# A change to a kernel

A Trainium2 kernel in Tile. Each change is traced through the code before it is run; then its result is given, and at the end why.

## The inputs

From the reference program:

~~~python
D_MODEL = 2048
BATCH = 1
SEQ = 256
DEPTH = 2
N_MIXERS = 2
N_MLSTM = (DEPTH + 1) // 2
N_GDN = DEPTH // 2
CHUNK = 64
EPS = 1e-6
ML_H = 4
ML_DV = D_MODEL // ML_H
ML_DQK = ML_DV // 2
GATE_SOFTCAP = 15.0
GK_H = 16
GV_H = 32
GD_K = 128
GD_V = 128
CONV_K = 4
MEM_LEN = 256
XA_H = 4
XA_DH = 128
D_FF = 4 * D_MODEL
ML_SPLITS = np.cumsum([ML_H * ML_DQK, ML_H * ML_DQK, ML_H * ML_DV, ML_H * ML_DV, ML_H]).tolist()
ML_IN = 2 * ML_H * ML_DQK + 2 * ML_H * ML_DV + 2 * ML_H
GDN_QKV = 2 * GK_H * GD_K + GV_H * GD_V
GDN_SPLITS = np.cumsum([GDN_QKV, GV_H * GD_V, GV_H]).tolist()
GDN_IN = GDN_QKV + GV_H * GD_V + 2 * GV_H
kernel_name = "hybrid_mlstm_gdn_memxattn_sandwich"
_drawn_inputs = setup_inputs
def setup_inputs(seed: int = 0) -> dict:
    key = jax.random.key(seed)
    ks = jax.random.split(key, 24)
    f32 = jnp.float32
    def nrm(k, shape, fan_in):
        return jax.random.normal(k, shape, f32) * (fan_in ** -0.5)
    def gain(k, shape):
        return 1.0 + 0.02 * jax.random.normal(k, shape, f32)
    dt = jnp.exp(jax.random.uniform(ks[20], (N_GDN, GV_H), f32) * (math.log(0.1) - math.log(0.001)) + math.log(0.001))
    return {
        "x": jax.random.normal(ks[0], (BATCH, SEQ, D_MODEL), f32),
        "mem": jax.random.normal(ks[1], (BATCH, MEM_LEN, D_MODEL), f32),
        "norm_g": gain(ks[2], (DEPTH, 6, D_MODEL)),
        "mem_norm_g": gain(ks[3], (D_MODEL,)),
        "w_mem_kv": nrm(ks[4], (D_MODEL, 2 * XA_H * XA_DH), D_MODEL),
        "w_xq": nrm(ks[5], (DEPTH, D_MODEL, XA_H * XA_DH), D_MODEL),
        "w_xo": nrm(ks[6], (DEPTH, XA_H * XA_DH, D_MODEL), XA_H * XA_DH),
        "w_up": nrm(ks[7], (DEPTH, D_MODEL, D_FF), D_MODEL),
        "w_down": nrm(ks[8], (DEPTH, D_FF, D_MODEL), D_FF),
        "mlstm_w_in": nrm(ks[9], (N_MLSTM, D_MODEL, ML_IN), D_MODEL),
        "mlstm_b_gates": jnp.concatenate([0.1 * jax.random.normal(ks[10], (N_MLSTM, ML_H), f32),
                                          3.0 + 3.0 * jax.random.uniform(ks[11], (N_MLSTM, ML_H), f32)], axis=-1),
        "mlstm_head_g": gain(ks[12], (N_MLSTM, ML_H * ML_DV)),
        "mlstm_w_out": nrm(ks[13], (N_MLSTM, ML_H * ML_DV, D_MODEL), ML_H * ML_DV),
        "gdn_w_in": nrm(ks[14], (N_GDN, D_MODEL, GDN_IN), D_MODEL),
        "gdn_conv_w": nrm(ks[15], (N_GDN, CONV_K, GDN_QKV), CONV_K),
        "gdn_a_log": jnp.log(jax.random.uniform(ks[16], (N_GDN, GV_H), f32, 1.0, 16.0)),
        "gdn_dt_bias": dt + jnp.log(-jnp.expm1(-dt)),
        "gdn_norm_g": gain(ks[17], (N_GDN, GD_V)),
        "gdn_w_out": nrm(ks[18], (N_GDN, GV_H * GD_V, D_MODEL), GV_H * GD_V),
    }
def setup_inputs(seed=0):
    import zlib
    import numpy as np
    out = dict(_drawn_inputs(seed))
    spreads = {}
    factors = {}
    for name, (base, spread) in spreads.items():
        noise = np.random.default_rng([zlib.crc32(name.encode()), seed]).standard_normal(out[name].shape)
        drawn = base * np.exp(spread * noise) if base else spread * noise
        out[name] = __import__('jax').numpy.asarray(drawn.astype(out[name].dtype))
    for name, factor in factors.items():
        out[name] = (out[name] * factor).astype(out[name].dtype)
    return out
~~~

## The kernel

This version passes the check below. Parts that the changes do not touch are left out, as marked.

~~~python
from contextlib import ExitStack
import concourse.bass as bass
from concourse import mybir
from concourse.masks import make_identity
from concourse._compat import with_exitstack
F32 = mybir.dt.float32
F32R = mybir.dt.float32r
AF = mybir.ActivationFunctionType
ALU = mybir.AluOpType
AX = mybir.AxisListType
PSUM = bass.MemoryType.PSUM
P = 128
T = 256
D = 2048
KB = D // P
UK = 4
UN = 512
# ... lines 18 to 20 left out
GV_H, GK_H = 32, 16
# ... lines 22 to 31 left out
class Weights:
# ... lines 33 to 38 left out
        self.first, self.n_pair, self.more, self.halves, self.last = 0, 0, None, 0, None
# ... lines 40 to 45 left out
    def add_pair(self, key, w, k0, n0, parts, whole):
        src = w[k0 : k0 + 2 * P, n0 : n0 + 2 * UN]
        self.plan += [(key, src, (part, whole)) for part in parts]
    def after(self, load):
        if self.last:
            self.tc.add_manual_dep(load.ins, self.last.ins.name, mybir.DependencyInfo(
                mybir.DependencyClass.NoSync, mybir.DependencyReason.DATA), reason="issue order")
        self.last = load
# ... lines 54 to 98 left out
    def begin(self, place=None):
# ... lines 100 to 102 left out
        key, src, part = self.plan[self.done]
# ... lines 104 to 120 left out
        for k0 in range(0, kb, hb):
# ... lines 122 to 128 left out
            def split(follow=None, k0=k0, raw=raw):
# ... lines 130 to 133 left out
                if kb == KB and n < P:
                    h_, l_ = ht[:, k0 : k0 + hb, 0:n], ht[:, k0 : k0 + hb, n : 2 * n]
# ... lines 136 to 145 left out
                h_, l_ = ht[:, k0 : k0 + hb, :n], lt[:, k0 : k0 + hb, :n]
# ... lines 147 to 165 left out
def trunk(ctx: ExitStack, tc, x, mem, norm_g, mem_norm_g, w_mem_kv, w_xq, w_xo, w_up, w_down,
# ... lines 167 to 169 left out
    V, S, G, PE = nc.vector, nc.scalar, nc.gpsimd, nc.tensor
# ... lines 171 to 173 left out
    acts = ctx.enter_context(tc.tile_pool(name="acts", bufs=1))
    tmp = ctx.enter_context(tc.tile_pool(name="tmp", bufs=2))
# ... lines 176 to 228 left out
        G.affine_select(out=m, in_=m, compare_op=op, fill=0.0, base=0, pattern=[[mult, P]], channel_multiplier=-mult)
# ... lines 230 to 233 left out
    def behind(ins, *others):
        for o in others:
            tc.add_manual_dep(ins.ins, o.ins.name, mybir.DependencyInfo(
                mybir.DependencyClass.NoSync, mybir.DependencyReason.DATA), reason="issue order")
# ... lines 238 to 250 left out
    def psum(name):
        return ps.tile([P, 512], F32, tag="ps", bufs=3, name=name)
    def acc(name):
        return ps.tile([P, 512], F32, tag="acc", bufs=5, name=name)
    def t256(name, bufs=4):
        return tmp.tile([P, T], F32, tag="t256", bufs=bufs, name=name)
# ... lines 257 to 275 left out
                junk = tmp.tile([P, 512], F32, tag="pair", bufs=3, name="junk")
# ... lines 277 to 287 left out
    def split_into(dst, src, scale=None):
# ... lines 289 to 302 left out
        for i, s_ in enumerate(parts):
# ... lines 304 to 310 left out
        S.activation(dst, src, AF.Sqrt, bias=bias, scale=scale)
        V.reciprocal(dst, dst)
    def spread(dst, col0, col1, other=None):
# ... lines 314 to 326 left out
    def prod_feat(key, srcs, n_fb, evac, wide=True, before=None, lead=None, apart=None, begun=None, slot=None):
        nk = len(srcs)
        by_token = lambda ap, t: ap.rearrange("p (h t x) -> p h t x", h=2, t=2)[:, :, t, :]
        for c0 in range(0, n_fb, 4):
            nf = min(4, n_fb - c0)
            accs, k, last_t = None, 0, first_m if begun else None
            if lead and c0 == 0:
                accs = [acc(f"{key}{f}") for f in range(nf)]
                units = [ws.take(key, 1) for _ in range(2)]
                for t in range(2):
                    for i, (hi, lo, kb, n) in enumerate(units):
                        for j in (0, 2, 1, 3):
                            s_ = srcs[i * UK + j]
# ... lines 340 to 348 left out
            while k < nk:
# ... lines 350 to 371 left out
                for f, j in order:
                    a, kk = accs[f], k + j
                    wh, wl = hi[j][:, f * P : f * P + fw], lo[j][:, f * P : f * P + fw]
                    if wide:
# ... lines 376 to 381 left out
                        m = PE.matmul(a[:fw, T:], wl, srcs[kk][:, 0:T], start=False, stop=(kk == nk - 1),
                                      skip_group_check=True)
# ... lines 384 to 393 left out
    def prod_tall(key, srcs, n_fb, evac, ahead=None, then=None, wide=False, slot=None):
        for f in range(n_fb):
            hi, lo, nk, n = ws.take(key, ahead)
            a = acc(f"{key}{f}")
            for k in range(nk):
                if wide:
                    PE.matmul(a, hi[k], srcs[k][:, :], start=(k == 0), stop=False, skip_group_check=True)
                    m = PE.matmul(a[:, T:], lo[k], srcs[k][:, 0:T], start=False, stop=(k == nk - 1),
                                  skip_group_check=True)
# ... lines 403 to 430 left out
    def prod_tok(key, srcs, n_ch, evac, after=None, post=None, start=None, free=None, split=False, slot=None):
# ... lines 432 to 434 left out
        def fetch(i):
            c, k = steps[i]
            if k == 0:
                if start:
                    start(c)
                for t in range(2):
                    accs[c, t] = acc(f"{key}{c}_{t}")
            units[i] = ws.take(key, 2 if i == 0 and nk == UK else None)
# ... lines 443 to 461 left out
        for p_ in pairs:
            last = p_[-1] == len(steps) - 1
# ... lines 464 to 513 left out
    class Chunk:
        def __init__(self, c):
            self.c = c
        def __getitem__(self, at):
            p, t, s_ = at
# ... lines 519 to 554 left out
    class Post:
# ... lines 556 to 563 left out
        def load_gain(self, ch):
# ... lines 565 to 568 left out
            src = norm_g[self.l : self.l + 1, self.s, ch * 512 : (ch + 1) * 512]
# ... lines 570 to 593 left out
                    self.y3[t] = tmp.tile([P, 512], F32, tag="pair", bufs=3, name="y3")
# ... lines 595 to 620 left out
        def half(self, ch, t):
# ... lines 622 to 624 left out
            for i in (0, 2, 1, 3):
# ... lines 626 to 628 left out
                g_, d, s_ = gain(*self.nxt, kb), self.h[kb], banks[i // 2][:, i % 2 * P : (i % 2 + 1) * P]
# ... lines 630 to 700 left out
    first = []
# ... lines 702 to 729 left out
    last = []
# ... lines 731 to 761 left out
    prod_feat("k_m", mh, XA_H, lambda f, a: join(a, "km", dst=kmT[:, f, :]), begun=next_chunk)
# ... lines 763 to 775 left out
    def h_forms(h):
        j = len(forms)
        full = tmp.tile([P, 2, T], F32, tag="pair", bufs=3, name="full")
# ... lines 779 to 781 left out
        s_ = tmp.tile([P, 4, P], F32, tag="gain", name="ssum")
        if j < 4:
            hl = acts.tile([P, 2, 4, P], F32R, tag=f"y{j}", name=f"s{j}")
            h_, l_ = hl[:, 0], hl[:, 1]
        else:
            h_, l_ = (acts.tile([P, 4, P], F32R, tag=f"u{2 * j + i}", name=f"s{j}_{i}") for i in range(2))
        V.tensor_tensor(s_[:, 0], a21, a22, ALU.add)
        V.tensor_tensor(s_[:, 2], a11, a21, ALU.subtract)
        V.tensor_tensor(s_[:, 1], s_[:, 0], a11, ALU.subtract)
        V.tensor_tensor(s_[:, 3], a12, s_[:, 1], ALU.subtract)
        S.copy(h_, s_)
        V.tensor_tensor(l_, s_, h_, ALU.subtract)
        forms.append((h_, l_))
# ... lines 795 to 806 left out
    V.tensor_tensor(kmT, kmT, rm_b[:, None, :].to_broadcast([P, XA_H, T]), ALU.mult)
# ... lines 808 to 812 left out
    def x_rest(c):
        if todo:
            k, t = todo.pop(0)
            xrms.add(xk[k][:, t, :], t, k)
    def mlstm(sc, h, rms, before):
        rs = Scales(rms.rstd, "ml")
        qk = [acts.tile([P, 2, T], F32, tag=f"u{f}", name=f"qk{f}") for f in range(8)]
        def ev_qk(f, s_, a):
            d, h_ = qk[f][:, s_, :], t256("h_qk")
            with tc.high_priority(offset=URGENT):
                S.copy(d, a[:, 0:T])
                S.copy(h_, a[:, T:])
            return nc.gpsimd.dma_start(d, h_, accum_op=ALU.add)
        vs = {}
        def keep_v(g, banks, part):
            if part == 0:
                vs.update((2 * g + i, sc.tile([P, 2, 512], F32, tag="v", bufs=4, name="v")) for i in range(2))
                vs["m"] = [tmp.tile([P, 512], F32, tag="pair", bufs=3, name=f"m{i}") for i in (1, 6, 7)]
            (c11, c21), (c12, c22) = ([vs[2 * g + i][:, t, :] for t in range(2)] for i in range(2))
            m1, m6, m7 = vs["m"]
            to = (m1, c11, c12, c22, m6, m7, c21)
            for i in ((0, 1, 2), (3, 4, 5, 6))[part]:
                vs["last"] = S.activation(to[i], banks[i], AF.Copy, scale=-1.0 if i == 6 else 1.0)
# ... lines 836 to 843 left out
        form = lambda i, j: tuple(s_[:, i, :] for s_ in forms[j])
# ... lines 845 to 853 left out
        p_ = raw_gates.pop()(end_q)
# ... lines 855 to 857 left out
        S.activation(th, gz, AF.Tanh, scale=1.0 / CAP)
# ... lines 859 to 867 left out
        for f in range(4, KB):
            hi, lo, nk, _ = ws.take("qk")
            a = psum("qk")
            for k in range(nk):
                PE.matmul(a, hi[k], h[k][:, :], start=(k == 0), stop=False, skip_group_check=True)
            for k in range(nk):
                PE.matmul(a[:, T:], lo[k], h[k][:, 0:T], start=False, stop=(k == nk - 1), skip_group_check=True)
            joined = ev_qk(f % 8, f // 8, a)
            for _ in range(1 if f < 11 else 2):
                if rest:
                    d, a = rest.pop(0)
                    behind(nc.gpsimd.dma_start(d, a, accum_op=ALU.add), joined)
            for g, j, part in v_after[f]:
                if (j, part) == (0, 0):
                    banks = [acc(f"m{i}") for i in range(5)] + [psum(f"m{i}") for i in range(5, 7)]
# ... lines 883 to 901 left out
        def mm(*a, **kw):
            behind(PE.matmul(*a, **kw), at[0])
        def sums_of(hd):
            l0, l1 = ls[hd] = t256("l0"), sc.tile([P, P], F32, tag="l1", name="l1")
# ... lines 906 to 908 left out
        def decay(hd):
            (l0, l1), ep = ls.pop(hd), psum("ep")
            mm(ep[:, 0:P], tri_gt, l0[:, 0:P], start=True, stop=False, skip_group_check=True)
            mm(ep[:, P : 2 * P], tri_gt, l1, start=False, stop=False, skip_group_check=True)
            mm(ep[:, 2 * P : 3 * P], tri_gt, l0[:, P:], start=False, stop=False, skip_group_check=True)
            mm(ep[:, 2 * P : 3 * P], ones, l1, start=False, stop=True, skip_group_check=True)
# ... lines 915 to 919 left out
        def scores(hd):
            sp, dm = psum("sp"), dms.pop(hd)
            for blk, st, tt in ((0, 0, 0), (1, 1, 1), (2, 0, 1)):
                for f in range(2):
                    mm(sp[:, blk * P : (blk + 1) * P], qk[hd * 2 + f][:, 1, st * P : (st + 1) * P],
                       qk[hd * 2 + f][:, 0, tt * P : (tt + 1) * P], start=(blk == 0 and f == 0),
                       stop=(f == 1), skip_group_check=True)
# ... lines 927 to 930 left out
        def denom(hd):
            dp = psum("dp")
            for t, blks in ((0, (0,)), (1, (2, 1))):
                for i, b in enumerate(blks):
                    mm(dp[:, 2 * t : 2 * t + 2], pm[hd][:, b, :], ones[:, 0:2], start=(i == 0), stop=(i == len(blks) - 1))
# ... lines 936 to 943 left out
        def scale_v(hd):
            for t in range(2):
                v = vs[hd][:, t, :]
                behind(S.activation(v, v, AF.Copy, scale=rs.tok[:, t : t + 1]), vs["last"])
        def values(hd, f0):
            if f0 == 0:
                sums[hd] = sc.tile([P, T], F32, tag="hs", name="hs")
            for f in (f0, f0 + 1):
                v, c, np_ = vs[hd], f * P, psum("np")
                mm(np_[:, 0:T], v[:, 0, c : c + P], pm[hd][:, 0:3:2, :], start=True, stop=False, skip_group_check=True)
                mm(np_[:, P:T], v[:, 1, c : c + P], pm[hd][:, 1, :], start=False, stop=True, skip_group_check=True)
                S.copy(num[hd][:, f, :], np_[:, 0:T])
                add_square(sums[hd], num[hd][:, f, :], f == 0, V)
        def norm(hd):
            cb = sums[hd, "cb"] = sc.tile([P, 2], F32, tag="cb", name="cb")
            rd_ = rds.pop(hd)
            V.tensor_tensor(cb, token_sums([sums.pop(hd)], "hs", at[0]), rd_, ALU.mult)
# ... lines 961 to 963 left out
        def scale_num(hd):
            cb, cp = sums.pop((hd, "cb")), psum("cp")
# ... lines 966 to 996 left out
    def cross(sc, l, lead):
# ... lines 998 to 1009 left out
        def ev_q(f, b):
            qT = sc.tile([P, T], F32, tag="xq", name="xq")
            join(b, "xq", dst=qT)
            sp = psum("xs")
# ... lines 1014 to 1032 left out
        def attend(f):
            tp = psum("xt")
# ... lines 1035 to 1038 left out
            S.copy(prT, tp.rearrange("p (m t) -> p m t", m=2))
            op = psum("xop")
# ... lines 1041 to 1045 left out
        for halves, others in ((lead.units[1][1:], soft[0]), (ws.begin(), done[1])):
            for half in halves:
                for ins, other in zip(half(), others):
                    behind(ins, other)
# ... lines 1050 to 1052 left out
        def held(a, v):
            behind(a, split_a)
            behind(v, split_v)
# ... lines 1056 to 1062 left out
    class Half:
# ... lines 1064 to 1067 left out
        def evac(self, f, b):
            if f % 4 == 0:
                self.full = self.mp.tile([P, 4, T], F32, tag="u32", bufs=2, name="u32")
            full, h_ = self.full[:, f % 4, :], t256("h_up")
            with tc.high_priority(offset=URGENT):
                S.copy(full, b.t[:, 0:T])
                self.copied = a = S.copy(h_, b.t[:, T:])
# ... lines 1075 to 1083 left out
        def flush(cls, other=None, n=FK):
            now, cls.late = cls.late[:n], cls.late[n:]
            for half, f, all_ in now:
                full = all_[:, f % 4, :]
                a = S.activation(full, full, AF.Relu)
                if other:
                    behind(a, other)
# ... lines 1091 to 1094 left out
        def combos(self, half, all_):
            a = all_.rearrange("p (j i) (t x) -> p j i t x", j=2, t=2)
            (a11, a21), (a12, a22) = ([a[:, :, i, t, :] for t in range(2)] for i in range(2))
            s_ = self.mp.tile([P, 4, 2, P], F32, tag="ssum", name="ssum")
            i = (1, 0, 1, 2, 0, 1, 2, 0, 1, 2, 0, 1, 0, 1)[self.made]
            h_, l_ = (acts.tile([P, 4, 2, P], F32R, tag=f"y{2 + n}", name=f"s{n}") if i == 2 else
                      self.mp.tile([P, 4, 2, P], F32R, tag=f"s{n}{i}", name=f"s{n}") for n in range(2))
            Half.made += 1
            V.tensor_tensor(s_[:, 0], a21, a22, ALU.add)
            V.tensor_tensor(s_[:, 2], a11, a21, ALU.subtract)
            V.tensor_tensor(s_[:, 1], s_[:, 0], a11, ALU.subtract)
            V.tensor_tensor(s_[:, 3], a12, s_[:, 1], ALU.subtract)
            S.copy(h_, s_)
            V.tensor_tensor(l_, s_, h_, ALU.subtract)
            self.forms.append((h_, l_))
        def form(self, i, j):
            h_, l_ = self.forms[j // 2]
            return h_[:, i, j % 2, :], l_[:, i, j % 2, :]
# ... lines 1113 to 1115 left out
    def mlp(l, lead):
        mp_stack = ExitStack()
        mp = ws.tsum = mp_stack.enter_context(tc.tile_pool(name="mp", bufs=1))
# ... lines 1119 to 1121 left out
        prod_feat("up", h, FK, cur.evac, lead=lead)
# ... lines 1123 to 1127 left out
        def send(count, after=None, copied=None):
            for i, n, st in pending[:count]:
                if copied:
                    behind(S.copy(st[:1, 0, 0:1], st[:1, 0, 0:1]), copied)
                known = [k in written for k in range(i, i + n)]
                written.update(range(i, i + n))
                for k, m in ((0, n),) if len(set(known)) == 1 else ((k, 1) for k in range(n)):
                    d = nc.gpsimd.dma_start(sums_d[:, i + k : i + k + m, :], st[:, k : k + m, :],
                                            **(dict(accum_op=ALU.add) if known[k] else {}))
                    if after:
                        behind(d, after)
            del pending[:count]
        def keep(i, tiles, tag=None):
# ... lines 1141 to 1143 left out
            else:
                st = tmp.tile([P, 1, 512], F32, tag="pair", bufs=3, name="kept")
            for q, b in enumerate(tiles):
                S.copy(st[:, q, :], b)
            store(i, n, st)
        def keep_group(g, banks, part):
# ... lines 1150 to 1152 left out
            elif part == 0:
# ... lines 1154 to 1159 left out
        def keep_plain(ch, t, a):
            st = tmp.tile([P, 1, 512], F32, tag="pair", bufs=3, name="kept")
# ... lines 1162 to 1165 left out
            S.copy(st[:, 0, :], a)
            store({(0, 0): 8, (1, 0): 9, (1, 1): 12}[ch, t], 1, st)
            if t and ch:
                V.tensor_tensor(minus[0], minus[0], st, ALU.add)
                store(13, 1, minus.pop())
# ... lines 1171 to 1186 left out
        def half_sums():
            c11, c21, c12, c22 = (y[2 + ch][:, t, :] for ch in range(2) for t in range(2))
            one, two = (tmp.tile([P, 512], F32, tag="gain", name=f"m{i}") for i in (1, 6))
# ... lines 1190 to 1201 left out
            m7 = tmp.tile([P, 512], F32, tag="gain", name="m7")
# ... lines 1203 to 1210 left out
        for c in range(NQ - 1):
            full, half, end = c in FULL, c == FULL[-1] + 1, c == NQ - 2
            nxt = Half(mp, (c + 1) % 2, not end, not end)
            for f in range(FK):
                hi, lo, nk, _ = ws.take("up")
                a = psum("up")
                for k in range(nk):
                    PE.matmul(a, hi[k], h[k][:, :], start=(k == 0), stop=False, skip_group_check=True)
                for k in range(nk):
                    PE.matmul(a[:, T:], lo[k], h[k][:, 0:T], start=False, stop=(k == nk - 1), skip_group_check=True)
# ... lines 1221 to 1225 left out
                elif pending:
                    send(1, copied=nxt.copied)
                if end and f == 4:
                    y.update(zip((0, 1), new_y(0)))
                    kept = [tmp.tile([P, 512], F32, tag="pair", bufs=3, name=f"m{i}") for i in range(7) if i in (0, 4, 5)]
# ... lines 1231 to 1239 left out
                if j == 0 and parts[0] == 0:
                    banks = [acc(f"m{i}") for i in range(5)] + [psum(f"m{i}") for i in range(5, 7)]
# ... lines 1242 to 1272 left out
        def last(ch, t, a):
# ... lines 1274 to 1279 left out
        prod_tok("down", u, 4, last, split=True)
# ... lines 1281 to 1284 left out
        S.activation(e, a, AF.Exp, scale=-1.0)
# ... lines 1286 to 1295 left out
    def gdn(g0, lead):
        h, rms = lead.h, lead.x_rms
        at_d = tc.dram_tile([GV_H // 4, P, 6, 4, P], F32, name="at_d")
# ... lines 1299 to 1302 left out
        v_d = tc.dram_tile([GV_H // 4, P, 2, 512], F32, name="v_d")
# ... lines 1304 to 1306 left out
        nrk = g0.tile([P, 2, GK_H], F32, name="nrk")
        bq = g0.tile([P, 2, GK_H], F32, name="bq")
        def conv(ch, a, dst):
            pad = gp.tile([P, 3 + T], F32, tag="pad", bufs=4, name="pad")
            G.memset(pad[:, 0:3], 0.0)
# ... lines 1312 to 1314 left out
            c = t256("cv")
# ... lines 1316 to 1318 left out
            S.activation(dst, c, AF.Silu)
# ... lines 1320 to 1324 left out
        def store_v(c):
            for t in range(2):
                vp = psum("vp")
# ... lines 1328 to 1330 left out
                S.copy(o_, vp)
                nc.gpsimd.dma_start(v_d[c, :, t, :], o_)
        gp_stack = ExitStack()
        gp = gp_stack.enter_context(tc.tile_pool(name="gp", bufs=1))
        with tc.tile_pool(name="gd1", bufs=1) as sc:
            dtb = sc.tile([P, 32], F32, name="dtb")
            nc.scalar.dma_start(dtb, gdn_dt_bias[0:1].to_broadcast([P, 32]))
            na = sc.tile([P, 32], F32, name="na")
            nc.scalar.dma_start(na, gdn_a_log[0:1].to_broadcast([P, 32]))
            z = sc.tile([P, 2, 64], F32, name="ab_z")
            def gates():
                p_ = prod_few("ab", h)
# ... lines 1343 to 1349 left out
                for t in range(2):
                    V.scalar_tensor_tensor(g[:, t, :], z[:, t, 32:64], -1.0, na, ALU.mult, ALU.mult)
                p_ = psum("suf")
# ... lines 1353 to 1367 left out
            def load_rows(grp):
                rows_of[grp] = []
                for tt in range(2):
                    r_ = acts.tile([P, 4, P], F32, tag=f"u{8 + grp % 2 * 2 + tt}", name="grow")
                    src = g_d[grp * 4 : grp * 4 + 4, tt * P : (tt + 1) * P]
                    nc.gpsimd.dma_start(r_, src.unsqueeze(0).to_broadcast([P, 4, P]))
                    rows_of[grp].append(r_)
            def decays(grp, other):
                dm = [acts.tile([P, 2, 3, P], F32, tag=f"y{grp % 2 * 2 + i}", name="gdm") for i in range(2)]
                gr = rows_of.pop(grp)
                for kh in range(2):
                    for v2 in range(2):
                        hh = kh * 2 + v2
                        hv = grp * 4 + hh
                        for tt in range(2):
                            behind(V.tensor_scalar(dm[kh][:, v2, tt, :], gr[tt][:, hh, :], cum[:, tt, hv : hv + 1],
                                                   cml[:, tt, hv : hv + 1], ALU.min, ALU.subtract), other)
                        behind(V.tensor_scalar(dm[kh][:, v2, 2, :], gr[1][:, hh, :], sufb[:, hv : hv + 1], None,
                                               ALU.add), other)
                    S.activation(dm[kh], dm[kh], AF.Exp)
                if grp + 2 < GV_H // 4:
                    load_rows(grp + 2)
                return dm
            qks, rks, later = {}, {}, []
            def prod_q(c):
# ... lines 1393 to 1397 left out
                if c:
                    prod_tall("gq", h, 4, ev, wide=True, slot=lambda m: turn(m, later.pop(0) if later else []))
                else:
                    prod_feat("gq", h, 4, ev, lead=lead)
                    behind(S.activation(na, na, AF.Exp), lead.last_a)
# ... lines 1403 to 1405 left out
            def turn(m, todo):
                at_m[:] = [m]
                while todo:
                    do, *args = todo.pop(0)
                    do(*args)
            def g_mm(*a, **kw):
                behind(PE.matmul(*a, **kw), at_m[0])
# ... lines 1413 to 1416 left out
            def l2_sums(c, i0):
                sp = l2["sp"] = l2["sp"] if i0 else psum("l2")
                for i in (i0, i0 + 1):
                    sq = l2.pop(i)
# ... lines 1421 to 1429 left out
                V.tensor_scalar(nrk[:, :, c * 4 : c * 4 + 4], rk, -1.0, None, ALU.mult)
# ... lines 1431 to 1435 left out
            def pair(c, g, kh):
                grp = 2 * c + g
                dm, at = gdms[grp]
                i = g * 2 + kh
                t_, rk = qks[grp // 2][i], rks[grp // 2]
                gm = sc.tile([P, 2, 3, P], F32, tag="gm", bufs=2, name="gm")
                p0, p1 = psum("g0"), psum("g1")
                g_mm(p0, t_[:, 0, 0:P], t_.rearrange("p a t -> p (a t)"), start=True, stop=True)
                g_mm(p1[:, 0:T], t_[:, 0, P:], t_[:, :, P:], start=True, stop=True)
# ... lines 1445 to 1450 left out
                for v2 in range(2):
                    hh = kh * 2 + v2
                    ends[:] = [V.tensor_tensor(at[:, :, hh, :].rearrange("p (a b) i -> p a b i", a=2), gm,
                                               dm[kh][:, v2, :, :][:, None, :, :].to_broadcast([P, 2, 3, P]), ALU.mult)]
                if kh == 0:
                    return
                nc.gpsimd.dma_start(at_d[grp], at)
                for tt in range(2):
                    base = (tt * GV_H + grp * 4) * 2
                    for b in range(4):
                        r_ = slice(b * 32, b * 32 + 32)
                        nc.gpsimd.dma_start(a_d[base : base + 8, b % 2].rearrange("(g c) j i -> c j g i", c=2)[b // 2],
                                            at[r_, tt, :, r_])
            def early_z(c):
# ... lines 1465 to 1468 left out
                turns = [[(squares_of, c, 0)], [], [], [(l2_sums, c, 0), (squares_of, c, 2)], [(l2_sums, c, 2)],
                         [(decay, c, 0), (pair, c, 0, 0)], [(pair, c, 0, 1)], [(decay, c, 1), (pair, c, 1, 0)],
                         [(pair, c, 1, 1)]]
# ... lines 1472 to 1474 left out
                prod_tok("gz", h, 1, ev, slot=lambda m: turn(m, turns.pop(0)))
# ... lines 1476 to 1480 left out
                    cum, cml, sufb = gates()
                    load_rows(0)
                    load_rows(1)
                early_z(c)
            prod_v(0, lambda m: turn(m, later.pop(0) if later else []))
            prod_v(1)
            store_v(0)
            p_ = psum("rkT")
            PE.transpose(p_[:32, 0:P], nrk.rearrange("p t h -> p (t h)"), ident)
            rkt = sc.tile([32, P], F32, name="rkt")
            V.tensor_scalar(rkt, p_[:32, 0:P], -1.0, None, ALU.mult)
            for v2 in range(2):
                nc.gpsimd.dma_start(rk_d[:, v2, :], rkt)
        with tc.tile_pool(name="gd2", bufs=1) as sc:
            def solve():
                rki = sc.tile([P, 2, 1, 32], F32, name="rki")
                nc.gpsimd.dma_start(rki, rk_d.rearrange("r v (c i) -> (r v c) i", c=2))
                tm = sc.tile([P, 2, 32, 32], F32, name="tm")
                tn = [acts.tile([P, 32, 32], F32, tag=f"y{2 + i}", name="tnt") for i in range(2)]
                clear = G.memset(tm, 0.0)
                G.memset(tm.rearrange("p s c i -> p s (c i)")[:, :, 0:1024:33], 1.0)
                work = g0.tile([P, 2560], F32, tag="at", name="solve_w")
                am = work[:, 0:2048].rearrange("p (s j i) -> p s j i", s=2, j=32)
                pv = work[:, 2048:].rearrange("p (s c) -> p s c", s=2)
                d_ = nc.gpsimd.dma_start(work[:, 0:2048], a_d.rearrange("p s j i -> p (s j i)"))
                behind(clear, d_)
                after = yield
                behind(V.tensor_tensor(am, am, rki.to_broadcast([P, 2, 32, 32]), ALU.mult), after)
                for s in range(31):
                    n, w = 31 - s, s + 1
                    p_ = pv[:, :, 0 : w * n].rearrange("p s (c i) -> p s c i", i=n)
                    m = V.tensor_tensor(p_, tm[:, :, 0:w, s : s + 1].to_broadcast([P, 2, w, n]),
                                        am[:, :, s : s + 1, s + 1 :].to_broadcast([P, 2, w, n]), ALU.mult)
                    behind(m, after)
                    V.tensor_tensor(tm[:, :, 0:w, s + 1 :], tm[:, :, 0:w, s + 1 :], p_, ALU.subtract)
                    after = yield
                nc.gpsimd.dma_start(t_d, tm)
                for i in range(2):
                    V.tensor_copy(tn[i], tm[:, i].rearrange("p c i -> p i c"))
                    nc.gpsimd.dma_start(tn_d[:, i], tn[i])
            solver = solve()
            next(solver)
            for c in range(2, 8):
                prod_v(c)
                n = steps.get(c, 0)
                try:
                    for i in range(n):
                        solver.send(padded[i * 4 // n - 4])
                except StopIteration:
                    pass
                store_v(c - 1)
# ... lines 1532 to 1560 stand in the diff
                    nc.gpsimd.dma_start(zss[grp], z_d[grp - 4])
            def together(m, first):
                if first:
                    behind(m, first)
                return first or m
# ... lines 1566 to 1620 stand in the diff
                        for hh in range(4):
                            PE.matmul(cp[:, hh * P : (hh + 1) * P], aa[:, 2, hh, :], w[:, 0, hh * P : (hh + 1) * P],
                                      start=(hh == 0), stop=(hh == 3), skip_group_check=True)
                        for kh in range(2):
                            s_ = slice(kh * T, kh * T + T)
                            hk = grp * 2 + kh
                            V.scalar_tensor_tensor(vt[:, 1, s_], cp[:, s_], nrk[:, 1, hk : hk + 1], vt[:, 1, s_],
                                                   ALU.mult, ALU.add)
                        load_ab(grp + 1, 0)
                    wp = psum("wp")
                    for hh in range(4):
                        PE.matmul(wp[:, hh * P : (hh + 1) * P], tf[:, tt, hh, :], vt[:, tt, hh * P : (hh + 1) * P],
                                  start=(hh == 0), stop=(hh == 3), skip_group_check=True)
                    S.copy(w[:, tt, :], wp)
                ops = []
                ss = sc.tile([P, 2, 4], F32, tag="ss", bufs=2, name="ss")
                for tt in range(2):
                    op = psum("op")
                    for hh in range(4):
                        for st in range(tt + 1):
                            PE.matmul(op[:, hh * P : (hh + 1) * P], aq[:, 1 if st else tt * 2, hh, :],
                                      w[:, st, hh * P : (hh + 1) * P], start=(hh == 0 and st == 0),
                                      stop=(hh == 3 and st == tt), skip_group_check=True)
                    sq = tmp.tile([P, 4, P], F32, tag="pair", bufs=3, name="osq")
                    S.activation(sq, op.rearrange("p (h e) -> p h e", h=4), AF.Square)
                    V.tensor_reduce(ss[:, tt, :], sq, AX.X, ALU.add)
                    ops.append(op)
                load_ab(grp + 1, 1)
                for tt in range(2):
                    sv = ss[:, tt, :].rearrange("p (k v) -> p k v", k=2)
                    V.scalar_tensor_tensor(sv, sv, 1.0 / 128, bq[:, tt, grp * 2 : grp * 2 + 2].unsqueeze(2).to_broadcast(
                        [P, 2, 2]), ALU.mult, ALU.add)
                S.sqrt(ss, ss)
                V.reciprocal(ss, ss)
                for tt in range(2):
                    for hh in range(4):
                        s_ = slice(hh * P, (hh + 1) * P)
                        V.scalar_tensor_tensor(zs[:, tt, s_], ops[tt][:, s_], ss[:, tt, hh : hh + 1], zs[:, tt, s_],
                                               ALU.mult, ALU.mult)
                tps, lead_ = [psum("otp") for _ in range(2)], None
                for i in (3, 1, 2, 0):
                    for t in (1, 0):
                        lead_ = together(PE.transpose(tps[i % 2][:, i // 2 * T + t * P : i // 2 * T + (t + 1) * P],
                                                      zs[:, t, i * P : (i + 1) * P], ident), lead_)
                for i in (3, 2, 1, 0):
                    split_into(ys[i], tps[i % 2][:, i // 2 * T : (i // 2 + 1) * T], cols[:, COL_GDN : COL_GDN + 1])
                load_z(grp + 1)
            def gate(g4):
                zs = acts.tile([P, 2, 512], F32, tag=f"y{g4 % 2}", name="zs")
                prod_tok("gz", h, 1, lambda ch, t, a: S.activation(zs[:, t, :], a, AF.Silu, scale=rs.tok[:, t : t + 1]))
                return zs
# ... lines 1672 to 1681 left out
            def later(ch):
                core(4 + ch, zss.pop(4 + ch), y2[ch * 4 : ch * 4 + 4])
# ... lines 1684 to 1686 left out
    for l in range(2):
        if l == 0:
            with tc.tile_pool(name="ml", bufs=2) as sc:
                y, post = mlstm(sc, h0, xrms, x_rest)
            ts_stack.close()
        else:
            ws.first = 400
            with tc.tile_pool(name="g0", bufs=1) as g0:
                y, post = gdn(g0, lead)
            ws.first = 0
        with tc.tile_pool(name="wx", bufs=1) as wx:
            key, free = (("g_out", (("u", 8), ("u", 0))), ("m_out", (("h", 8), ("u", 0))))[l == 0]
            lead = out_proj(key, y, post, free, l == 1, wx)
            with tc.tile_pool(name="xa", bufs=2) as sc:
# ... lines 1701 to 1721 left out
~~~

## The check

Each version is built for the chip and then run in the instruction-level simulator with its race detector on. The run must end, and the outputs must be finite and agree with the reference within bounds. A version can fail by a data race, a semaphore race, a deadlock, NaN or inf, wrong values, a read of memory that it has not written, or a refusal by the build. The simulator fills memory that was never written with NaN and refuses most reads of bytes that still belong to an earlier tile. Tile gives a tile its slot at its first write; tiles of one tag take their slots in the order in which the code first writes them, while other ready work may be reordered; a deadlock over slots is found when the kernel is built.

## Change 1, to the kernel above

~~~diff
--- before.py
+++ after.py
@@ -1532,29 +1532,49 @@
         gp_stack.close()
         with tc.tile_pool(name="gd3", bufs=1) as sc:
             tfs = [sc.tile([P, 2, 4, P], F32, name=f"tf{i}") for i in range(2)]
-            tns = [sc.tile([P, 2, 4, 64], F32, name=f"tn{i}") for i in range(2)]
+            tls, x32s = ([sc.tile([P, 4, 32], F32, name=f"{n}{i}") for i in range(2)] for n in ("tl", "x32_"))
+            tns = [sc.tile([P, 4, 64], F32, name=f"tn{i}") for i in range(2)]
             for tf, tn in zip(tfs, tns):
                 G.memset(tf, 0.0)
-                G.memset(tn[0:32, :, :, 32:], 0.0)
+                for c2 in range(2):
+                    G.memset(tn[c2 * 64 : c2 * 64 + 32, :, 32:], 0.0)
+            B = [slice(b * 32, b * 32 + 32) for b in range(4)]
+            nr32, nr64 = (sc.tile([P, GK_H], F32, name=f"nr{n}") for n in (32, 64))
+            for dst, tt, b in ((1, 0, 1), (3, 0, 3), (2, 1, 1), (0, 1, 3)):
+                V.tensor_copy(nr32[B[dst]], nrk[B[b], tt, :])
+            V.tensor_copy(nr64[64:, :], nrk[64:, 0, :])
+            V.tensor_copy(nr64[0:64, :], nrk[64:, 1, :])
             ab = g0.tile([P, 6, 4, P], F32, tag="at", name="ab")
+            x64s = [ab[:, 1, i * 2 : i * 2 + 2, :].rearrange("p a (b i) -> p (a b) i", b=2) for i in range(2)]
             half = [slice(c2 * 64, c2 * 64 + 64) for c2 in range(2)]
             vs, zss = {}, {}
             def load(grp):
                 vs[grp] = sc.tile([P, 2, 512], F32, tag="vt", bufs=2, name="vt")
-                tf, tn = tfs[grp % 2], tns[grp % 2]
+                tf, tn, tl, x32, x64 = (t[grp % 2] for t in (tfs, tns, tls, x32s, x64s))
+                fetch = nc.gpsimd.dma_start
+                for c2 in range(2):
+                    fetch(x32[B[3 - 2 * c2]], at_d[grp][B[2 * c2], 1, :, B[2 * c2 + 1]])
+                fetch(x64[64:], at_d[grp][0:64, 1, :, 64:])
                 for tt in range(2):
                     base = (tt * GV_H + grp * 4) * 2
                     for c2 in range(2):
                         for i in range(2):
-                            r_, c_ = slice(c2 * 64 + i * 32, c2 * 64 + i * 32 + 32), slice(i * 32, i * 32 + 32)
+                            b = c2 * 2 + i
                             t_, n_ = (d[base : base + 8, i].rearrange("(g c) j i -> c j g i", c=2)[c2] for d in (t_d, tn_d))
-                            nc.gpsimd.dma_start(tf[r_, tt, :, r_], t_)
-                            if c2 == 0 or i == 0:
-                                nc.gpsimd.dma_start(tn[r_, tt, :, c_], n_)
-                nc.gpsimd.dma_start(vs[grp], v_d[grp])
+                            if i == 0:
+                                fetch(tl[B[3 - b if tt else b]], n_)
+                            elif tt:
+                                fetch(x32[B[3 - b]], t_)
+                            if c2 == 0:
+                                fetch(tn[B[tt * 2 + i], :, B[i]], n_)
+                            elif tt:
+                                fetch(x64[B[i], :, B[i]], t_)
+                            fetch(tf[B[b], tt, :, B[b]], t_)
+                fetch(vs[grp], v_d[grp])
             def load_ab(grp, i):
                 if grp < GV_H // 4:
-                    nc.gpsimd.dma_start(ab[:, i * 3 : i * 3 + 3], at_d[grp][:, i * 3 : i * 3 + 3])
+                    s_ = slice(3, 6) if i else slice(0, 3, 2)
+                    nc.gpsimd.dma_start(ab[:, s_], at_d[grp][:, s_])
             def load_z(grp):
                 if 4 <= grp < GV_H // 4:
                     zss[grp] = sc.tile([P, 2, 512], F32, tag="zs", name="zs")
@@ -1566,55 +1586,64 @@
             def core(grp, zs, ys):
                 if grp + 1 < GV_H // 4:
                     load(grp + 1)
-                vt, tf, tn = vs.pop(grp), tfs[grp % 2], tns[grp % 2]
+                vt = vs.pop(grp)
+                tf, tn, tl, x32, x64 = (t[grp % 2] for t in (tfs, tns, tls, x32s, x64s))
                 aa, aq = ab[:, 0:3], ab[:, 3:6]
                 w = vt
-                q1 = [slice(c2 * 64, c2 * 64 + 32) for c2 in range(2)]
-                q2 = [slice(c2 * 64 + 32, c2 * 64 + 64) for c2 in range(2)]
+                at_p = []
+                def mm(out, l_, r_, first, last):
+                    m = PE.matmul(out, l_, r_, start=first, stop=last, skip_group_check=True)
+                    behind(m, *at_p)
+                    at_p[:] = [m]
+                def scaled(name, src, nr, n):
+                    na_ = t256(name)
+                    V.tensor_tensor(na_[:, 0 : 4 * n].rearrange("p (k i) -> p k i", k=2),
+                                    src[:, 0 : 4 * n].rearrange("p (k i) -> p k i", k=2),
+                                    nr[:, grp * 2 : grp * 2 + 2].unsqueeze(2).to_broadcast([P, 2, 2 * n]), ALU.mult)
+                    return na_
                 np_ = psum("np")
-                for tt in range(2):
-                    for hh in range(4):
-                        for c2 in range(2):
-                            c = (tt * 4 + hh) * 32
-                            PE.matmul(np_[q2[c2], c : c + 32], aa[q1[c2], tt, hh, q2[c2]], tn[q1[c2], tt, hh, 0:32],
-                                      start=(tt == 0 and hh == 0), stop=(tt == 1 and hh == 3), skip_group_check=True)
-                na_ = t256("na")
-                for c2 in range(2):
-                    V.tensor_tensor(na_[q2[c2]].rearrange("p (t k i) -> p t k i", t=2, k=2),
-                                    np_[q2[c2], 0:T].rearrange("p (t k i) -> p t k i", t=2, k=2),
-                                    nrk[q2[c2], :, grp * 2 : grp * 2 + 2].unsqueeze(3).to_broadcast([32, 2, 2, 64]),
-                                    ALU.mult)
-                xp, lead_ = psum("xp"), None
-                for tt in range(2):
-                    for hh in range(4):
-                        c = (tt * 4 + hh) * 32
-                        at_end = dict(start=(tt == 0 and hh == 0), stop=(tt == 1 and hh == 3), skip_group_check=True)
-                        for c2 in (1, 0):
-                            t2 = tf[q2[c2], tt, hh, q2[c2]]
-                            lead_ = together(PE.matmul(xp[q1[c2], c : c + 32], na_[q2[c2], c : c + 32], t2, **at_end), lead_)
-                        together(PE.matmul(xp[q2[0], c : c + 32], tf[q2[0], tt, hh, q2[0]], na_[q2[0], c : c + 32], **at_end),
-                                 lead_)
-                x4 = lambda r_: xp[r_, 0:T].rearrange("p (t h i) -> p t h i", t=2, h=4)
-                V.tensor_copy(tn[q2[0], :, :, 0:32], x4(q2[0]))
-                for c2 in range(2):
-                    S.copy(tf[q1[c2], :, :, q2[c2]], x4(q1[c2]))
+                for hh in range(4):
+                    c, ends_ = slice(hh * 32, hh * 32 + 32), (hh == 0, hh == 3)
+                    for c2 in range(2):
+                        mm(np_[B[2 - 2 * c2], c], x32[B[3 - 2 * c2], hh, :], tl[B[3 - 2 * c2], hh, :], *ends_)
+                    for c2 in range(2):
+                        mm(np_[B[2 * c2 + 1], c], aa[B[2 * c2], 0, hh, B[2 * c2 + 1]], tl[B[2 * c2], hh, :], *ends_)
+                na_ = scaled("na", np_, nr32, 32)
+                at_p.clear()
+                xp = psum("xp")
+                for hh in range(4):
+                    c, d, first, last = slice(hh * 32, hh * 32 + 32), slice(P + hh * 32, P + hh * 32 + 32), hh == 0, hh == 3
+                    up = lambda b: tf[B[b], 0, hh, B[b]]
+                    mm(xp[B[1], c], na_[B[0], c], x32[B[0], hh, :], first, last)
+                    mm(xp[B[2], c], na_[B[3], c], up(3), first, last)
+                    mm(xp[B[0], c], na_[B[1], c], up(1), first, last)
+                    mm(xp[B[3], c], na_[B[2], c], x32[B[2], hh, :], first, last)
+                    mm(np_[B[1], d], up(1), na_[B[1], c], first, last)
+                    mm(np_[B[2], d], x32[B[2], hh, :], na_[B[2], c], first, last)
+                x4 = lambda b: xp[B[b], 0:P].rearrange("p (h i) -> p h i", h=4)
+                n4 = lambda b: np_[B[b], P:T].rearrange("p (h i) -> p h i", h=4)
+                V.tensor_copy(tn[B[1], :, 0:32], n4(1))
+                V.tensor_copy(tn[B[3], :, 0:32], n4(2))
+                V.tensor_copy(tf[B[2], 0, :, B[3]], x4(2))
+                V.tensor_copy(x64[B[0], :, B[1]], x4(1))
+                V.tensor_copy(tf[B[2], 1, :, B[3]], x4(1))
+                S.copy(tf[B[0], 0, :, B[1]], x4(0))
+                S.copy(tf[B[0], 1, :, B[1]], x4(3))
                 np_ = psum("np")
                 xp = psum("xp")
+                at_p.clear()
+                for hh in range(4):
+                    c, ends_ = slice(hh * 64, hh * 64 + 64), (hh == 0, hh == 3)
+                    mm(np_[half[0], c], x64[half[1], hh, :], tn[half[1], hh, :], *ends_)
+                    mm(np_[half[1], c], aa[half[0], 0, hh, half[1]], tn[half[0], hh, :], *ends_)
+                na_ = scaled("na", np_, nr64, 64)
+                at_p.clear()
+                for hh in range(4):
+                    c, ends_ = slice(hh * 64, hh * 64 + 64), (hh == 0, hh == 3)
+                    mm(xp[half[1], c], na_[half[0], c], x64[half[0], hh, :], *ends_)
+                    mm(xp[half[0], c], na_[half[1], c], tf[half[1], 0, hh, half[1]], *ends_)
                 for tt in range(2):
-                    for hh in range(4):
-                        c = (tt * 4 + hh) * 64
-                        PE.matmul(np_[half[1], c : c + 64], aa[half[0], tt, hh, half[1]], tn[half[0], tt, hh, :],
-                                  start=(tt == 0 and hh == 0), stop=(tt == 1 and hh == 3), skip_group_check=True)
-                na_ = tmp.tile([P, 512], F32, tag="pair", bufs=3, name="na")
-                V.tensor_tensor(na_[half[1]].rearrange("p (t k i) -> p t k i", t=2, k=2),
-                                np_[half[1]].rearrange("p (t k i) -> p t k i", t=2, k=2),
-                                nrk[half[1], :, grp * 2 : grp * 2 + 2].unsqueeze(3).to_broadcast([64, 2, 2, P]), ALU.mult)
-                for tt in range(2):
-                    for hh in range(4):
-                        c = (tt * 4 + hh) * 64
-                        PE.matmul(xp[half[0], c : c + 64], na_[half[1], c : c + 64], tf[half[1], tt, hh, half[1]],
-                                  start=(tt == 0 and hh == 0), stop=(tt == 1 and hh == 3), skip_group_check=True)
-                S.copy(tf[half[0], :, :, half[1]], xp[half[0]].rearrange("p (t h i) -> p t h i", t=2, h=4))
+                    S.copy(tf[half[0], tt, :, half[1]], xp[half[tt], 0:T].rearrange("p (h i) -> p h i", h=4))
                 for tt in range(2):
                     if tt == 1:
                         cp = psum("cp")
~~~

### Trace

1. The diff, in order.
 - `tns` shrinks from [P,2,4,64] to [P,4,64]. New tiles are `tls` and `x32s` ([P,4,32] each, two of each), plus `nr32` and `nr64` ([P,16]). The `tn` memset now covers two partition ranges.
 - `x64s` are two [P,4,64] views of `ab[:, 1]`, where `ab` is the pool `g0` tile with tag `at`.
 - `load` fetches more blocks: `x32`, `x64`, `tl`, a repacked `tn`, and `tf` as before.
 - `load_ab` at i=0 skips plane 1 through `slice(0, 3, 2)`.
 - In `core`, the 32-level and 64-level block inverses use one head loop. Token half 1 sits on other partitions than token half 0. The PSUM banks are `np`, `xp`, `np`, `xp` from tag `ps`, and `na_` now comes from `t256` both times.

2. Space. The removed `tns` took 2 × 2048 = 4096 B per partition. The new tiles take 2 × 1024 + 4 × 512 + 2 × 64 = 4224 B. The growth is 128 B. `x64s` adds nothing, being a view.

3. 32-level sources. In the old code, for each c2, np at block 2·c2+1 is aa[q1,q2]ᵀ · tn[q1].
 - Half 0: `aa[B[2 * c2], 0, hh, B[2 * c2 + 1]]` with `tl[B[2 * c2]]`. `fetch(tl[B[3 - b if tt else b]], n_)` at tt=0 fills B0 and B2. These agree.
 - Half 1: c2=0 reads x32[B3] and tl[B3]. x32[B3] comes from `at_d[grp][B[0], 1, :, B[1]]`, and tl[B3] is b=0. c2=1 reads x32[B1] (at_d B2 rows, B3 columns) and tl[B1] (b=2).
 - The outputs go to np B2 (b=1) and B0 (b=3), the mirror 3−b. All four quadrants of columns 0:128 are written before `scaled` reads `[:, 0:128]`.

4. Is the scaling paired correctly? The tuples (1,0,1), (3,0,3), (2,1,1), (0,1,3) put half 0's b=1 and b=3 on B1 and B3, and half 1's b=1 and b=3 on B2 and B0. This matches step 3. The broadcast `[P, 2, 2 * n]` at n=32 spans 64 columns per key head, which is two value heads of 32. At n=64 it spans 128, and 4·64 = 256 fits `t256`. Only one tensor input is in PSUM, and both inputs start at partition 0.

5. 32-level second product.
 - Half 0: xp[B0] from na[B1] and up(1); xp[B2] from na[B3] and up(3); np[B1, 128:] from up(1) and na[B1].
 - Half 1: `elif tt: fetch(x32[B[3 - b]], t_)` puts b=1 in B2 and b=3 in B0. xp[B3] (b=0) uses na[B2] and x32[B2]. xp[B1] (b=2) uses na[B0] and x32[B0]. np[B2, 128:] uses x32[B2].
 - All of these equal the old products.

6. Accumulation bits and row tiles. Is any bank × quadrant hit by two starts at once, or by two row tiles? In the first np loop the row→column pairs are 3→2, 1→0, 0→1 and 2→3. In xp they are 0→1, 3→2, 1→0 and 2→3. In the second use of np they are 1→1 and 2→2. The start in np's quadrants 1 and 2 clears bits that, as the Trainium skill's PSUM page says, leave the data alone, and columns 0:128 were already consumed by `na_`, which those matmuls need. Heads 1 to 3 go to fresh columns whose bits are clear, so they overwrite. Quadrant 1 of np changes its row tile from 0 to 1 only across the read into `na_`. This closes.

7. Evacuation. `tn[B[1], :, 0:32]` takes n4(1) and `tn[B[3], :, 0:32]` takes n4(2), which is half 1 laid out in natural order on partitions 64:128. Columns 32:64 of B1 and B3, and 0:32 of B0 and B2, come from `fetch(tn[B[tt * 2 + i], :, B[i]], n_)`. Columns 32:64 of B0 and B2 are memset. `tn` is therefore fully written. The four off-diagonal `tf` blocks are tf[B0,0], tf[B2,0], tf[B2,1] from x4(1), and tf[B0,1] from x4(3). All are correct.

8. 64-level first product. `np_[half[1]]` uses aa plane 0 and tn[half0]. `np_[half[0]]` uses `x64[half[1]]`, filled whole by `fetch(x64[64:], at_d[grp][0:64, 1, :, 64:])`, and tn[half1]. Half 1's result sits on partitions 0:64, and `nr64[0:64]` is `nrk[64:, 1, :]`. Correct.

9. 64-level second product. Half 0 reads `tf[half[1], 0, hh, half[1]]`, whose lower-left 32×32 block is zero from `G.memset(tf, 0.0)`. Half 1 reads `x64[half[0], hh, :]`, that is partitions 0:64 and all 64 columns for each head. Who writes each 32×32 block of it?
 - rows B0, columns B0: `fetch(x64[B[i], :, B[i]], t_)`, i=0, c2=1, tt=1.
 - rows B1, columns B1: the same line, i=1.
 - rows B0, columns B1: `V.tensor_copy(x64[B[0], :, B[1]], x4(1))`.
 - rows B1, columns B0: no line printed so far in this step writes it.

10. Could the last block be filled another way? The bytes are `ab[32:64, 1, ...]`, the first 32 of every 64 columns. The candidates are:
 - `load_ab`: at i=0 it now takes planes 0 and 2, and at i=1 planes 3 to 5. Plane 1, which the old slice 0:3 loaded, is skipped.
 - `fetch(x64[64:], ...)`: partitions 64 to 127 only.
 - the memsets in this hunk: `tf` and parts of `tn` only.
 - the other parity view: grp%2=0 takes `ab[:, 1, 0:2, :]` and grp%2=1 takes `ab[:, 1, 2:4, :]`. These are disjoint, and each has the same gap.
 The old code needed no zeroing of `ab`, since every plane was loaded whole. A few lines after `core` are left out, but the setup between the allocation of `ab` and `core` is printed in full and holds no such write.

11. What do those bytes hold? `ab` shares tag `at` in `g0` with `work` (`solve_w`, [P,2560]), whose floats 0:2048 were filled by the `a_d` load. Plane 1 is floats 512 to 1023, so it lies inside that earlier tile's bytes. `ab` takes the slot after `work`, and its writes never cover this block. In the first group, the first `mm(xp[half[1], c], na_[half[0], c], x64[half[0], hh, :], ...)` has the block in its moving operand. The simulator refuses most reads of bytes that still belong to an earlier tile. The read does not depend on schedule, because no write exists that could come earlier.

12. Remaining places. `S.copy(tf[half[0], tt, :, half[1]], xp[half[tt], ...])` picks half 0 from xp[0:64] and half 1 from xp[64:128], which is right. `load(grp + 1)` at the start of a core writes the other parity of x32, x64 and tl, last read one core earlier, and those are tracked accesses. `at_p` chains only matmuls in program order and is cleared between phases. `aa[:, 2]` for the cross term is still loaded. The assignments to `first` and `last` are local to `core`, whose later printed lines do not use those names.

13. Weighing. Block placement, scaling and PSUM use all trace through. One fault stands and it is certain: rows 32:64, columns 0:32 of each head in `x64` need the zero that `tf` gets from its memset, and nothing writes them. The matmul reads them in the very first group. The forecast is a refused read of bytes still owned by the `solve_w` tile, ahead of any comparison of values.

Verdict before the run: it reads memory that it has not written, or goes out of bounds (chance of passing: 4 in 100).

### Result

The version read memory that it had not written, or went out of bounds.

~~~text
RuntimeError: Attempt to read data for sbuf tensor ab_16811 (id: 2401) accessed memory that's potentially conflicting with
  - solve_w_15070 (line 1502, id: 2206)
~~~

## Trying a fix

Steps 9 to 11 found this fault. The message's `ab_16811` is the new tile and `solve_w_15070` the earlier owner of tag `at`; partitions 32:64, columns 0:32 of each head in both `x64s` views lack a zero. One memset per view, before the first `load`, supplies it.

~~~diff
--- before.py
+++ after.py
@@ -1547,4 +1547,6 @@
             ab = g0.tile([P, 6, 4, P], F32, tag="at", name="ab")
             x64s = [ab[:, 1, i * 2 : i * 2 + 2, :].rearrange("p a (b i) -> p (a b) i", b=2) for i in range(2)]
+            for x64 in x64s:
+                G.memset(x64[B[1], :, 0:32], 0.0)
             half = [slice(c2 * 64, c2 * 64 + 64) for c2 in range(2)]
             vs, zss = {}, {}
~~~

The two memsets cover the only block of `x64[half[0]]` without a writer, and no later fetch or copy touches it, so the zeros last for all eight groups. No space is added. The memset becomes the first write of `ab` and waits for `solve_w`, as the first fetch already did. What remains is a value or race fault that the refused read hid; the other blocks and banks trace through, so a pass is likely. Chance of passing: 87 in 100.

The patched version passed the check.

The run confirms that the two memsets close the fault; the patched version was not run on a chip. The patch cures it: it supplies the zero that the product needs and keeps the whole change. It adds one small write per view before the first `load`, which no later group repeats. Clearing the block inside `load` would also serve, at one memset per group.

## Why change 1 failed

The deciding rule, that the simulator refuses most reads of bytes still belonging to an earlier tile, comes from the check's description. Before the change, `load_ab` loaded plane 1 whole, and the operand of this product was `tf`, which its memset had zeroed.

Zero is the value that `tf` holds in its lower-left block. On a chip (not run) the product would take in leftover solver numbers where the algebra needs zero, so the code shows harm as wrong values.

The trace in hindsight. The forecast before the first run was right. Steps 9 to 11 decided it: step 9 split the operand into four 32×32 blocks, step 10 excluded the other writers, and step 11 placed the plane inside `work`. Step 2's 4096, 4224 and 128 bytes recount correctly. Step 11's "In the first group" rests on left-out calls of `core`, but both parity views have the same gap. The patched version keeps the block mapping, scaling and bank use of steps 3 to 8, and its pass settles them for the simulator only.

To carry over. When a change moves an operand into another tile or view, list the writer of every block that its readers take in, the structural zeros included. A block without a writer holds an earlier tile's bytes or memory never written.
